# A change to a kernel

A Trainium2 kernel in raw Bass. Each change is traced through the code before it is run; then its result is given, and at the end why.

## The inputs

From the reference program:

~~~python
D_MODEL = 1024
BATCH = 1
SEQ = 512
DEPTH = 1
CHUNK = 64
Q_BLOCK = 128
EPS = 1e-6
NEG_INF = -1e30
MLA_HEADS = 8
MLA_Q_RANK = 384
MLA_KV_RANK = 256
MLA_NOPE_DIM = 64
MLA_ROPE_DIM = 32
MLA_V_DIM = 64
ROPE_BASE = 10000.0
SWA_Q_HEADS = 16
SWA_KV_HEADS = 2
SWA_GROUP = SWA_Q_HEADS // SWA_KV_HEADS
SWA_HEAD_DIM = 64
SWA_WINDOW = 128
SWA_WINDOW_CHUNKS = SWA_WINDOW // CHUNK
REL_BUCKETS = 32
REL_MAX_DIST = 128
D_FF = 2816
N_BRANCHES = 2
IN_SIZES = (MLA_Q_RANK, MLA_KV_RANK, MLA_ROPE_DIM,
            SWA_Q_HEADS * SWA_HEAD_DIM, SWA_KV_HEADS * SWA_HEAD_DIM, SWA_KV_HEADS * SWA_HEAD_DIM)
D_IN = sum(IN_SIZES)
IN_SPLIT_POINTS = tuple(int(s) for s in np.cumsum(IN_SIZES)[:-1])
MLA_OUT = MLA_HEADS * MLA_V_DIM
SWA_OUT = SWA_Q_HEADS * SWA_HEAD_DIM
kernel_name = "chunk_causal_hybrid_mla_swa_block"
_drawn_inputs = setup_inputs
def setup_inputs(seed: int = 0) -> dict:
    key = jax.random.key(seed)
    ks = jax.random.split(key, 24)
    def dense(k, fan_in, fan_out):
        return jax.random.normal(k, (DEPTH, fan_in, fan_out), jnp.float32) * fan_in ** -0.5
    def gain(k, dim):
        return 1.0 + 0.01 * jax.random.normal(k, (DEPTH, dim), jnp.float32)
    return {
        "x": jax.random.normal(ks[0], (BATCH, SEQ, D_MODEL), jnp.float32),
        "ffn1_norm": gain(ks[1], D_MODEL),
        "ffn1_w1": dense(ks[2], D_MODEL, D_FF),
        "ffn1_w3": dense(ks[3], D_MODEL, D_FF),
        "ffn1_w2": dense(ks[4], D_FF, D_MODEL),
        "mix_norm": gain(ks[5], D_MODEL),
        "w_in": dense(ks[6], D_MODEL, D_IN),
        "mla_q_norm": gain(ks[7], MLA_Q_RANK),
        "mla_w_uq": dense(ks[8], MLA_Q_RANK, MLA_HEADS * (MLA_NOPE_DIM + MLA_ROPE_DIM)),
        "mla_kv_norm": gain(ks[9], MLA_KV_RANK),
        "mla_w_ukv": dense(ks[10], MLA_KV_RANK, MLA_HEADS * (MLA_NOPE_DIM + MLA_V_DIM)),
        "rel_table": 0.5 * jax.random.normal(ks[11], (REL_BUCKETS, SWA_Q_HEADS), jnp.float32),
        "swa_sinks": 0.5 * jax.random.normal(ks[12], (DEPTH, SWA_Q_HEADS), jnp.float32),
        "w_gate": dense(ks[13], D_MODEL, N_BRANCHES * D_MODEL),
        "w_o_mla": dense(ks[14], MLA_OUT, D_MODEL),
        "w_o_swa": dense(ks[15], SWA_OUT, D_MODEL),
        "w_out": dense(ks[16], D_MODEL, D_MODEL),
        "ffn2_norm": gain(ks[17], D_MODEL),
        "ffn2_w1": dense(ks[18], D_MODEL, D_FF),
        "ffn2_w3": dense(ks[19], D_MODEL, D_FF),
        "ffn2_w2": dense(ks[20], D_FF, D_MODEL),
        "final_norm": 1.0 + 0.01 * jax.random.normal(ks[21], (D_MODEL,), jnp.float32),
    }
def setup_inputs(seed=0):
    import zlib
    import numpy as np
    out = dict(_drawn_inputs(seed))
    spreads = {}
    factors = {'ffn1_norm': 8.0,
     'mix_norm': 8.0,
     'mla_q_norm': 22.916,
     'mla_kv_norm': 25.453,
     'swa_sinks': 8.0,
     'ffn2_norm': 47.033,
     'final_norm': 30.078,
     'rel_table': 3.924}
    for name, (base, spread) in spreads.items():
        noise = np.random.default_rng([zlib.crc32(name.encode()), seed]).standard_normal(out[name].shape)
        drawn = base * np.exp(spread * noise) if base else spread * noise
        out[name] = __import__('jax').numpy.asarray(drawn.astype(out[name].dtype))
    for name, factor in factors.items():
        out[name] = (out[name] * factor).astype(out[name].dtype)
    return out
~~~

## The kernel

This version passes the check below. Parts that the changes do not touch are left out, as marked.

~~~python
import concourse.bass as bass
from concourse import mybir
from contextlib import ExitStack
import numpy as np
D, S, FF = 1024, 512, 2816
P = 128
KD = D // P
EPS = 1e-6
CHUNK = 64
NC = S // CHUNK
TT = S // P
NEG = -1e30
QR, KVR, ROPE, NOPE, VD = 384, 256, 32, 64, 64
MH = 8
SH, SKV, SD = 16, 2, 64
# ... lines 16 to 18 left out
NDIST = BAND + CHUNK - 1
PARTS = (8, 8, 6)
UNIT = 8 * P
LINE = 4 * S
STAGED, SPLIT = 4, 2
# ... lines 24 to 30 stand in the diff
UNITS = FFN2_U + FFN_UNITS
# ... lines 32 to 37 stand in the diff
W_STEPS, M_STEPS = NC * 2, MH * TT
STEPS = W_STEPS + M_STEPS
def fillers():
    def halves(kind, t):
        return [(kind, t, 0), (kind, t, 1)]
    pieces = (halves("latent", 0) + halves("latent", 1) + halves("latent", 2) + [("sum", 0, "kv"), ("kpe", 0, 0)]
              + [("latent", 3, 0), ("root", 0, "kv"), ("rest", 2, "q"), ("latent", 3, 1), ("newton", 0, "kv"),
# ... lines 45 to 52 stand in the diff
    plan = [pieces[:2]]
    for todo, steps in ((pieces[2:], W_STEPS - 3), (later, STEPS - W_STEPS + 3)):
        total, spent, at = sum(cost[p[0]] for p in todo), 0, 0
        for n in range(steps):
            plan.append([])
            while at < len(todo) and (spent + cost[todo[at][0]] / 2) * steps < total * (n + 1):
# ... lines 59 to 63 left out
def groups_by(u):
# ... lines 65 to 71 left out
    elif w < U_UK:
        g = G_LAT[w - U_LAT] + 1
# ... lines 74 to 80 stand in the diff
        g = G_OA + 2 * (w - U_OA + 1)
    else:
        g = G_OB + w - U_OB + 1
    return MIX_G + g
def used_up(kind, t, part):
    if kind == "uq":
        ends = {groups_by(MIX_U + w) - MIX_G - G_UQ - 1: w for w in range(U_UQ, U_GATE)}
        return ends.get(t)
    last = {"latent": part == 1, "uk": t == 3, "uv": t == 3, "gate": part == 1}.get(kind, False)
# ... lines 90 to 96 stand in the diff
    with ExitStack() as ctx:
        def sb(name, shape, dt=f32, scope=ctx, align=32):
            return scope.enter_context(nc.sbuf_tensor(name, shape, dt, align_bytes=align))
        def sem(name):
            return ctx.enter_context(nc.semaphore(name))
        var, rstd, corr, minus_half = (sb(n, [P, TT]) for n in ("var", "rstd", "corr", "minus_half"))
        gain = sb("gain", [P, 4 * KD + 5, 1])
        q_scale, q_minus = sb("q_scale", [P, TT]), sb("q_minus", [P, TT])
        sink = sb("sink", [P, 2, 4])
# ... lines 106 to 112 stand in the diff
        w_lo = sb("w_lo", [P, SPLIT, UNIT], f32r, align=LINE)
        x = sb("x", [P, KD, S])
        staged = sb("staged", [P, STAGED, UNIT])
        rms = sb("rms", [P, S])
# ... lines 117 to 120 left out
        rope_sb = sb("rope_sb", [P, S])
        bias = sb("bias", [P, SG // 2, SKV, BAND])
        with ExitStack() as ffn:
            h_hi = sb("h_hi", [P, max(PARTS), S], f32r, ffn, align=LINE)
            h_lo = sb("h_lo", [P, max(PARTS), S], f32r, ffn, align=LINE)
            a_rms = sb("a_rms", [P, 2, S], f32, ffn)
            silu = sb("silu", [P, 2, S], f32, ffn)
            hid = sb("hid", [P, 2, S], f32, ffn)
# ... lines 129 to 136 left out
        with ExitStack() as r:
            lat = sb("lat", [P, 5, S], f32, r)
# ... lines 139 to 143 left out
        gates = sb("gates", [P, KD, 2, S], f32, mix)
        with ExitStack() as r:
            om = sb("om", [P, 2, MH // 2, S], f32r, r, align=LINE)
        km = sb("km", [P, MH, S], f32, mix)
        qm = sb("qm", [P, MH, S], f32, mix)
        vm = sb("vm", [P, TT, MH * VD], f32, mix)
        qs = sb("qs", [P, SG // 2, NC, 2, CHUNK], f32, mix)
        vband = sb("vband", [P, NC, P], f32, mix)
        probs = sb("probs", [P, 2, S], f32, mix)
        probs_t = sb("probs_t", [P, 2, S], f32, mix)
# ... lines 154 to 165 stand in the diff
        grp_read = sem("grp_read")
        x_in = [sem(f"x_in{n}") for n in range(KD)]
        gain_in, const_in, rel_in, half_ready, table_in = (
            sem("gain_in"), sem("const_in"), sem("rel_in"), sem("half_ready"), sem("table_in"))
        first_in = [sem(f"first_in{n}") for n in range(2)]
        first_hi, first_lo, zero_made, early_in = sem("first_hi"), sem("first_lo"), sem("zero_made"), sem("early_in")
        xg_hi_done, xg_ready = sem("xg_hi_done"), sem("xg_ready")
        sq_done, acc_done, acc_clear = sem("sq_done"), sem("acc_done"), sem("acc_clear")
        ss_ready, root_ready = sem("ss_ready"), sem("root_ready")
        lat_log, lat_rooted, lat_step, lat_scaled = sem("lat_log"), sem("lat_rooted"), sem("lat_step"), sem("lat_scaled")
        q_hi_done, q_ready, rstd_step, q_scaled = sem("q_hi_done"), sem("q_ready"), sem("rstd_step"), sem("q_scaled")
        x_log, x_root, x_root_step, rms_ready = sem("x_log"), sem("x_root"), sem("x_root_step"), sem("rms_ready")
        tanh_done, silu_step, h_hi_done, h_ready = sem("tanh_done"), sem("silu_step"), sem("h_hi_done"), sem("h_ready")
# ... lines 179 to 184 stand in the diff
        den_step, swa_rden = sem("den_step"), sem("swa_rden")
        swa_probs, mla_probs = sem("swa_probs"), sem("mla_probs")
        t_ready, t_read, pv_done, o_read = sem("t_ready"), sem("t_read"), sem("pv_done"), sem("o_read")
        swa_hi_done, swa_ready = sem("swa_hi_done"), sem("swa_ready")
        om_hi_done, om_ready = sem("om_hi_done"), sem("om_ready")
        gate_tanh = sem("gate_tanh")
        sum_made, sum_hi_done, sum_ready = sem("sum_made"), sem("sum_hi_done"), sem("sum_ready")
        end_hi_done, end_lo_done = sem("end_hi_done"), sem("end_lo_done")
        end_ready, end_read, end_sq, end_acc, end_clear = (
            sem("end_ready"), sem("end_read"), sem("end_sq"), sem("end_acc"), sem("end_clear"))
        end_summed, end_root, end_step, end_rms = sem("end_summed"), sem("end_root"), sem("end_step"), sem("end_rms")
        out_scaled, out_made, out_sent = sem("out_scaled"), sem("out_made"), sem("out_sent")
# ... lines 197 to 213 left out
        def loop(eng, n, body, first=0, last=0):
            for i in range(first):
                body(i)
            if n - last - first == 1:
                body(first)
            elif n - last > first:
                with eng.Fori(first, n - last) as i:
                    body(i)
            for i in range(n - last, n):
                body(i)
# ... lines 224 to 226 left out
        def half_cols(half):
            return slice(half * HALF, (half + 1) * HALF)
# ... lines 229 to 247 left out
        def _(sp):
            def load(src, u, i=0):
                wait_past(sp, lo_done, u - STAGED + 1 + 4 * i)
                cols = int(np.prod(src.shape[1:]))
                sp.dma_start(staged[:, u % STAGED, 0:cols], src).then_inc(staged_in[u % STAGED], 16)
# ... lines 253 to 272 left out
            def first_loads():
                def x_tiles(*tiles):
                    for k in tiles:
                        sp.dma_start(x[:, k, :], x_t[:, k, :]).then_inc(x_in[k], 16)
# ... lines 277 to 286 left out
                for to, of in ((one, ones), (idn, ident)):
                    sp.dma_start(to.ap(), of).then_inc(early_in, 16)
                load(ffn1_w3[1], 3)
                for to, of in ((hot, onehot), (rel, rel_table)):
                    sp.dma_start(to.ap(), of).then_inc(rel_in, 16)
                for to, of in ((rope_sb, rope), (mask_sb, mask), (sink, sinks), (turn_sb, turn)):
                    sp.dma_start(to.ap(), of).then_inc(const_in, 16)
                sp.dma_start(rot[:, 0:KD * ROPE], w_kpe).then_inc(const_in, 16)
            ffn_loads(0, ffn1_w1, ffn1_w3, ffn1_w2)
            sp.wait_ge(rows_out, 16)
            for half in range(2):
                for pair in range(SG // 2):
                    src = bass.AP(bias_rows, (2 * pair + half) * CHUNK * NDIST + CHUNK - 1,
                                  [[NDIST - 1, CHUNK], [SG * CHUNK * NDIST, SKV], [1, BAND]])
                    sp.dma_start(bias[half * CHUNK:(half + 1) * CHUNK, pair], src).then_inc(bias_in, 16)
# ... lines 302 to 304 left out
            def tiles_of(w, first_unit):
                def body(i):
                    for j in range(4):
                        load(w[4 * i + j], MIX_U + first_unit + j, i)
                return body
            loop(sp, 2, tiles_of(w_in[7:7 + SG], U_QS))
            for t in range(5):
# ... lines 312 to 323 stand in the diff
            ffn_loads(FFN2_U, ffn2_w1, ffn2_w3, ffn2_w2)
            for half, first, end in SENT[0] + SENT[1]:
                sp.wait_ge(out_made, KD * half + end)
                sp.dma_start(out[:, first:end, half_cols(half)], x[:, first:end, half_cols(half)])\
                    .then_inc(out_sent, 16)
            sp.wait_ge(out_sent, 16 * sum(len(s) for s in SENT))
        @block.gpsimd
        def _(pool):
# ... lines 332 to 365 left out
            def send_bias_rows():
                pool.wait_ge(rel_copied, 1)
                src = rel_rows[:, :].unsqueeze(1).to_broadcast([SH, CHUNK, NDIST])
                pool.dma_start(bias_rows.ap(), src).then_inc(rows_out, 16)
# ... lines 370 to 372 left out
            pool.wait_ge(grp_ready, MIX_G)
# ... lines 374 to 380 left out
            def normalise(n):
                alone(swa_probs, n + 1)
                pool.wait_ge(swa_rden, n + 1)
                tiles = probs[:, n % 2, :].rearrange("p (t k) -> p t k", t=4)
# ... lines 385 to 391 stand in the diff
                    add_square(n, t - first)
                elif kind == "sum" and part == "q":
                    alone(root_ready, 1)
                    root(NORM_Q)
                elif kind == "kpe" and part == 1:
                    alone(kpe_ready, 1)
                    pool.wait_ge(kpe_step, 2)
                    pool.tensor_tensor(km[rope_rows, 0, :], km[rope_rows, 0, :], rot[rope_rows, :], ALU.add)\
                        .then_inc(kpe_ready, 1)
# ... lines 401 to 429 left out
        def _(act):
            act.dma_start(gain[:, :, 0], gains).then_inc(gain_in, 16)
            act.wait_ge(half_ready, 1)
            nc.scalar.activation(corr[:, :], minus_half[:, :], ACT.Copy).then_inc(table_in, 1)
            def split_hi(u, i=0):
# ... lines 435 to 438 left out
                if not (isinstance(i, int) and u + 4 * i < 2 * SPLIT):
                    act.wait_ge(grp_ready, groups_by(u - SPLIT) + 4 * i)
                nc.scalar.activation(w_hi[:, u % SPLIT, :], staged[:, u % STAGED, :], ACT.Copy).then_inc(hi_done, 1)
            def square(n, src, t, i=0):
                s = sq_base[n] + t
                nc.scalar.activation(sq[:, s % 2, :], src, ACT.Square).then_inc(sq_done, 1)
# ... lines 445 to 450 left out
            def up_tile(u, g, f, j, i):
                split_hi(u + SPLIT, i)
                act.wait_ge(grp_read, g + 1 + 4 * i)
                nc.scalar.activation(silu[:, j, :], a_rms[:, j, :], ACT.Tanh, scale=0.5).then_inc(tanh_done, 1)
                split_hi(u + 1 + SPLIT, i)
                act.wait_ge(grp_read, g + 2 + 4 * i)
                nc.scalar.activation(h_hi[:, 2 * i + j, :], hid[:, j, :], ACT.Copy).then_inc(h_hi_done, 1)
# ... lines 458 to 472 left out
            def x_norm_root(n, ahead=()):
# ... lines 474 to 476 left out
                act.wait_ge(ss_ready, X_NORMS.index(n) + 1)
                nc.scalar.activation(rms[:, :], bank[RMS_BANK][:, :], ACT.Ln, scale=1.0 / D).then_inc(x_log, 1)
# ... lines 479 to 556 left out
            def read_output(n):
                if n < W_STEPS and n % 2 == 1:
                    act.wait_ge(pv_done, n + 1)
                    nc.scalar.activation(qs[:, :, n // 2, :, :],
                                         bank[O_BANK][:, :].rearrange("p (a b c) -> p a b c", a=4, b=2),
                                         ACT.Copy).then_inc(o_read, 1)
# ... lines 563 to 567 left out
            def om_hi(pairs):
                for pair in pairs:
                    act.wait_ge(s_ready, STEPS)
                    act.wait_ge(o_read, NC + pair + 1)
                    nc.scalar.activation(om[:, 0, pair, :], qm[:, 2 * pair, :], ACT.Copy).then_inc(om_hi_done, 1)
            def filler(kind, t, part):
# ... lines 574 to 581 left out
                elif kind == "root" and part == "kv":
                    act.wait_ge(grp_read, g + G_SUM["kv"] + 1)
# ... lines 584 to 586 left out
                elif kind == "round":
                    act.wait_ge(lat_scaled, 1)
                    for k in LATENT[part][1]:
                        nc.scalar.activation(lat_hi[:, k, :], lat[:, k, :], ACT.Copy).then_inc(lat_hi_done, 1)
                elif kind == "uk":
                    act.wait_ge(grp_read, g + G_UK + t)
                    act.wait_ge(grp_ready, g + G_UK + t + 1)
                    b = filler_bank(G_UK + t)
                    nc.scalar.activation(km[0:NOPE, 2 * t, :], b[0:NOPE, :], ACT.Copy)
                    nc.scalar.activation(km[0:NOPE, 2 * t + 1, :], b[NOPE:2 * NOPE, :], ACT.Copy).then_inc(grp_read, 1)
                elif kind == "uv":
# ... lines 598 to 603 stand in the diff
                                         scale=0.5).then_inc(gate_tanh, 1)
            def split_next(pieces):
# ... lines 606 to 608 left out
            for w in range(U_LAT):
# ... lines 610 to 614 left out
                if w == 4:
                    act.wait_ge(vband_banked, 1)
                    for half in range(2):
                        nc.scalar.activation(vband[:, 4 * half:4 * half + 4, :].rearrange("p a b -> p (a b)"),
                                             bank[S_BANK + half][:, :], ACT.Copy).then_inc(vband_ready, 1)
# ... lines 620 to 637 left out
            def swa_hi(k):
                act.wait_ge(grp_ready, g + G_OA)
                nc.scalar.activation(xg_hi[:, k, :].rearrange("p (c q) -> p c q", c=NC), qs[:, k // 2, :, k % 2, :],
                                     ACT.Copy).then_inc(swa_hi_done, 1)
# ... lines 642 to 664 left out
            for half in range(HALVES):
                for k in range(KD):
# ... lines 667 to 672 left out
                    nc.scalar.activation(sq_end[:, k % 2, :], x[:, k, half_cols(half)], ACT.Square).then_inc(end_sq, 1)
# ... lines 674 to 683 left out
        def _(dve):
# ... lines 685 to 706 left out
            def query_scales():
# ... lines 708 to 721 left out
                nc.vector.tensor_scalar(q_minus[:, :], rstd[:, :], -M_SCALE, None, ALU.mult).then_inc(q_scaled, 1)
                dve.wait_ge(q_scaled, 1)
            def newton(r, sums, half_squared, step, done, signal):
                nc.vector.tensor_tensor(half_squared, r, r, ALU.mult).then_inc(step, 1)
                dve.wait_ge(step, 2 * done + 1)
                nc.vector.scalar_tensor_tensor(out=half_squared, in0=sums, scalar=-0.5 / D, in1=half_squared,
                                               op0=ALU.mult, op1=ALU.mult).then_inc(step, 1)
                dve.wait_ge(step, 2 * done + 2)
                nc.vector.scalar_tensor_tensor(out=r, in0=half_squared, scalar=1.5, in1=r, op0=ALU.add, op1=ALU.mult)\
                    .then_inc(signal, 1)
                dve.wait_ge(signal, done + 1)
            def make_rms(n):
                m = X_NORMS.index(n)
                dve.wait_ge(x_root, m + 1)
# ... lines 736 to 742 stand in the diff
                                               op0=ALU.add, op1=ALU.mult).then_inc(silu_step, 1)
                dve.wait_ge(silu_step, 2 * f + 1 + 4 * i)
                nc.vector.tensor_tensor(silu[:, j, :], silu[:, j, :], rms[:, :], ALU.mult).then_inc(silu_step, 1)
            def read_b(g, f, j, i):
# ... lines 747 to 753 stand in the diff
                finish_silu(f, j, i)
                read_b(g + 1, f, j, i)
                split_lo(u + 1 + SPLIT, i)
            def down_tiles(u, g, factor, layer, i):
# ... lines 758 to 764 stand in the diff
                        scale_lo(layer, j, i)
            def ffn_program(u, g, fb, layer, n, bring=None):
                for p, nf in enumerate(PARTS):
# ... lines 768 to 798 left out
            nc.vector.memset(rms[:, 0:WARM_COLS], 0.0).then_inc(zero_made, 1)
# ... lines 800 to 831 left out
            def relative_bias():
                dve.wait_ge(rel_banked, 1)
                nc.vector.tensor_copy(rel_rows[:, :], bank[S_BANK][0:SH, 0:NDIST]).then_inc(rel_copied, 1)
# ... lines 835 to 841 left out
            def scores(n):
# ... lines 843 to 863 left out
                else:
# ... lines 865 to 868 left out
                    nc.vector.tensor_scalar(nmax[:, n % 2, 0:1], smax[:, n % 2, 0:1], q_minus[:, i:i + 1], None,
                                            ALU.mult).then_inc(max_ready, 1)
            dsteps = [0]
            def normalise(n):
# ... lines 873 to 882 left out
                else:
# ... lines 884 to 887 left out
                    nc.vector.tensor_scalar(probs[:, n % 2, 0:keys], probs[:, n % 2, 0:keys], rden[:, n % 2, 0:1],
                                            None, ALU.mult).then_inc(mla_probs, 1)
# ... lines 890 to 894 left out
            def filler(kind, t, part):
                if kind == "latent" and part == 1:
                    gg = g + G_LAT[t]
                    dve.wait_ge(grp_ready, gg + 1)
                    nc.vector.tensor_tensor(lat[:, t, :], filler_bank(G_LAT[t])[:, :], rms[:, :], ALU.mult)\
                        .then_inc(grp_read, 1)
                elif kind == "sum" and part == "kv":
                    gg = g + G_SUM["kv"]
                    dve.wait_ge(grp_ready, gg + 1)
                    nc.vector.tensor_scalar(lat_half[:, :], filler_bank(G_SUM["kv"])[:, :], -0.5 / KVR, -0.5 * EPS,
                                            ALU.mult, ALU.add).then_inc(grp_read, 1)
# ... lines 906 to 910 left out
                elif kind == "newton":
                    dve.wait_ge(lat_rooted, 1)
                    nc.vector.tensor_tensor(root_sq[:, :], lat_root, lat_root, ALU.mult).then_inc(lat_step, 1)
                    dve.wait_ge(lat_step, 1)
                    nc.vector.tensor_tensor(root_sq[:, :], root_sq[:, :], lat_half[:, :], ALU.mult).then_inc(lat_step, 1)
                    dve.wait_ge(lat_step, 2)
                    nc.vector.scalar_tensor_tensor(out=lat_root, in0=root_sq[:, :], scalar=1.5, in1=lat_root,
                                                   op0=ALU.add, op1=ALU.mult).then_inc(lat_step, 1)
# ... lines 919 to 926 left out
                elif kind == "rest" and part == "q":
                    dve.wait_ge(q_hi_done, t - 1)
                    nc.vector.scalar_tensor_tensor(out=lat_lo[:, t, :], in0=lat[:, t, :],
                                                   scalar=gain[:, 4 * KD + t, :], in1=lat_hi[:, t, :].bitcast(f32),
                                                   op0=ALU.mult, op1=ALU.subtract).then_inc(q_ready, 1)
                elif kind == "rest":
                    for k in LATENT[part][1]:
                        dve.wait_ge(lat_hi_done, k + 1)
                        nc.vector.tensor_tensor(lat_lo[:, k, :], lat[:, k, :], lat_hi[:, k, :].bitcast(f32),
                                                ALU.subtract).then_inc(lat_ready, 1)
                elif kind == "kpe" and part == 0:
                    dve.wait_ge(grp_ready, g + G_KPE + 1)
# ... lines 939 to 945 stand in the diff
                        .then_inc(kpe_step, 1)
                    nc.vector.tensor_tensor(rot[cos_rows, :], b[sin_rows, :], rope_sb[sin_rows, :], ALU.mult)\
# ... lines 948 to 966 stand in the diff
                        .then_inc(grp_read, 1)
            def split_next(pieces):
# ... lines 969 to 971 left out
            for w in range(U_LAT):
                if w == 0:
                    split_lo(u + SPLIT)
                if w == 1:
# ... lines 976 to 979 left out
                    for h in range(SKV):
                        rows = slice(h * SD, (h + 1) * SD)
                        e = nc.vector.tensor_tensor(ks[rows, h, CHUNK:CHUNK + S], b[rows, :], rms[rows, :], ALU.mult)
                    e.then_inc(grp_read, 1)
                    dve.wait_ge(grp_ready, g + U_VS + 1)
# ... lines 985 to 990 left out
                if w >= U_QS:
                    dve.wait_ge(grp_ready, g + w + 1)
                    t = w - U_QS
                    nc.vector.scalar_tensor_tensor(out=qs[:, t // 2, :, t % 2, :],
# ... lines 995 to 997 left out
                                                   op0=ALU.mult, op1=ALU.mult).then_inc(grp_read, 1)
# ... lines 999 to 1015 left out
            for d in range(KD):
                dve.wait_ge(swa_hi_done, d + 1)
                nc.vector.tensor_tensor(xg_lo[:, d, :].rearrange("p (c q) -> p c q", c=NC), qs[:, d // 2, :, d % 2, :],
                                        xg_hi[:, d, :].bitcast(f32).rearrange("p (c q) -> p c q", c=NC),
                                        ALU.subtract).then_inc(swa_ready, 1)
# ... lines 1021 to 1027 stand in the diff
            def ob_tiles(i):
                for j in range(4):
                    k = 4 * i + j
                    split_lo(u + U_OB + j + SPLIT, i)
# ... lines 1032 to 1038 stand in the diff
                    nc.vector.tensor_tensor(gsum[:, j % 2, :], gates[:, k, 0, :], gates[:, k, 1, :], ALU.add)\
                        .then_inc(sum_made, 1)
            loop(dve, 2, ob_tiles, first=1)
            loop(dve, 2, lambda i: down_tiles(u + U_OUT, g + G_OUT, 0.5, 2, i))
# ... lines 1043 to 1049 left out
            def make_out(half, tiles):
                dve.wait_ge(out_scaled, KD * half + tiles[-1] + 1)
                for k in tiles:
                    nc.vector.tensor_tensor(x[:, k, half_cols(half)], x[:, k, half_cols(half)], rms[:, half_cols(half)],
                                            ALU.mult).then_inc(out_made, 1)
            for half in range(HALVES):
                for k in range(KD):
                    if half == 0 and k + AHEAD < KD:
# ... lines 1058 to 1064 stand in the diff
                        make_rms_end(0)
                    if half == 1 and k in OUT_0:
                        make_out(0, OUT_0[k])
# ... lines 1068 to 1070 left out
        def _(pe):
            def three(o, w_cols, u, hi, lo, start, stop):
                wh, wl = w_hi[:, u % SPLIT, w_cols], w_lo[:, u % SPLIT, w_cols]
                nc.tensor.matmul(o, wh, hi, start=start, stop=False)
                nc.tensor.matmul(o, wh, lo, start=False, stop=False)
                return nc.tensor.matmul(o, wl, hi, start=False, stop=stop)
            def unit_ready(u, i=0):
# ... lines 1078 to 1084 stand in the diff
                for k in range(nk):
                    if arrive:
                        pe.wait_ge(arrive[0], arrive[1] + k + 1)
                    last = three(o, slice(k * P, (k + 1) * P), u, *src(k), k == 0, k == nk - 1)
                last.then_inc(grp_ready, 1)
            def pair_product(u, g, src, nk, i=0, arrive=None):
                for half in range(2):
                    for j in range(2):
                        if half == 0:
                            unit_ready(u + j, i)
                            bank_free(g + j, i)
# ... lines 1096 to 1102 stand in the diff
            def from_x(k):
                return xg_hi[:, k, :], xg_lo[:, k, :]
# ... lines 1105 to 1152 left out
            def first_pair():
                for pair in range(KD // 2):
                    for j in range(2):
# ... lines 1156 to 1167 left out
                        if pair == KD // 2 - 1:
                            last.then_inc(grp_ready, 1)
# ... lines 1170 to 1174 left out
            def scores(n):
# ... lines 1176 to 1187 left out
                                                ks[:, :, c * CHUNK:c * CHUNK + BAND], start=True, stop=True)
                    last.then_inc(s_ready, 1)
# ... lines 1190 to 1196 stand in the diff
            pair_product(u, g, from_x, KD, arrive=(xg_ready, KD))
            sum_x_squares(NORM_MIX)
# ... lines 1199 to 1209 left out
            def transposes(n):
# ... lines 1211 to 1217 left out
                for t in range(4 if n < W_STEPS else m_step(n)[1] + 1):
                    to = (t % 2) * 2 + t // 2 if n < W_STEPS else t
                    last = nc.tensor.transpose(b[:, to * P:(to + 1) * P], probs[:, n % 2, t * P:(t + 1) * P], idn[:, :])
                last.then_inc(t_ready, 1)
            def swa_values(n):
# ... lines 1223 to 1226 left out
                for h in range(SKV):
                    rows = slice(h * SD, (h + 1) * SD)
# ... lines 1229 to 1231 left out
            def mla_values(n):
# ... lines 1233 to 1237 left out
                for t in range(i + 1):
                    for head in (h, h + 1):
                        rows = slice((head - h) * VD, (head - h + 1) * VD)
# ... lines 1241 to 1246 left out
            def latent(t):
                return lat_hi[:, t, :], lat_lo[:, t, :]
# ... lines 1249 to 1251 left out
            def half_product(uu, r, half):
# ... lines 1253 to 1257 left out
                if half == 1:
                    last.then_inc(grp_ready, 1)
            def filler(kind, t, part):
                if kind == "latent":
                    half_product(u + U_LAT + t, G_LAT[t], part)
                elif kind == "kpe" and part == 0:
                    o = next_bank(G_KPE)
                    pe.wait_ge(kpe_weights, 1)
                    for turn in range(2):
                        for c in range(P // ROPE):
                            k = 2 * c + turn
                            last = nc.tensor.matmul(o[c * ROPE:(c + 1) * ROPE, :], rot[:, k * ROPE:(k + 1) * ROPE],
                                                    x[:, k, :], start=turn == 0, stop=turn == 1)
                    last.then_inc(grp_ready, 1)
# ... lines 1272 to 1278 stand in the diff
                elif kind == "sum":
                    (sum_all if part == "kv" else sum_squares)(LATENT[part][0], next_bank(G_SUM[part]), grp_ready)
                elif kind == "uk":
                    unit_ready(u + U_UK)
                    o = next_bank(G_UK + t)[:, :]
                    pe.wait_ge(lat_ready, 2)
# ... lines 1285 to 1287 left out
                    last.then_inc(grp_ready, 1)
                elif kind == "uv":
                    unit_ready(u + U_UV)
                    slot = (u + U_UV) % SPLIT
# ... lines 1292 to 1297 left out
                        last = nc.tensor.matmul(o, cl, vh, start=False, stop=k == 1)
                    last.then_inc(grp_ready, 1)
# ... lines 1300 to 1310 stand in the diff
            for piece in PLAN[0][1:]:
                filler(*piece)
# ... lines 1313 to 1326 left out
            pe.wait_ge(om_ready, MH // 2)
            for d in range(KD):
                uu, gg = u + U_OA + d // 2, g + G_OA + d
                unit_ready(uu)
                if d < 2:
                    pe.wait_ge(grp_read, gg - 1)
# ... lines 1333 to 1336 left out
                last.then_inc(grp_ready, 1)
# ... lines 1338 to 1347 left out
            loop(pe, 2, ob_tiles)
            loop(pe, 2, out_tiles)
# ... lines 1350 to 1356 stand in the diff
                        pe.wait_ge(grp_read, LAST_G - 3 + n)
                    else:
# ... lines 1359 to 1387 left out
def buckets():
    half = BUCKETS // 2
# ... lines 1390 to 1392 left out
    large = exact + (np.log(np.maximum(a, 1).astype(np.float32) / np.float32(exact))
                     / np.float32(np.log(MAX_DIST / exact)) * np.float32(half - exact)).astype(np.int32)
    return np.where(n < 0, half, 0) + np.where(a < exact, a, np.minimum(large, half - 1))
def constants():
    onehot = (np.arange(BUCKETS)[:, None] == buckets()[None, :]).astype(np.float32)
# ... lines 1398 to 1410 stand in the diff
        return w.reshape(k // P, P, m // P, P).transpose(2, 1, 0, 3).reshape(m // P, P, k)
    def columns(v):
# ... lines 1413 to 1419 stand in the diff
    q_cols = w_in[:, q0:k0].reshape(D, SH, SD)[:, heads].reshape(D, SH * SD)
# ... lines 1421 to 1428 stand in the diff
    gate = tiles(a["w_gate"][0]).reshape(2, KD, P, D).transpose(1, 0, 2, 3)
    oa = tiles(a["w_o_mla"][0]).reshape(4, 2, P, 4 * P).transpose(0, 2, 1, 3)
    ob = a["w_o_swa"][0].reshape(SH, SD, D)[heads].reshape(SH * SD, D)
    gains = np.concatenate([columns(a[k].reshape(-1)) for k in
                            ("ffn1_norm", "mix_norm", "ffn2_norm", "final_norm", "mla_kv_norm", "mla_q_norm")], axis=1)
    head = np.arange(SH).reshape(SKV, 2, 2, 2).transpose(3, 1, 2, 0).reshape(2, 2, 4)
    sinks = np.repeat(a["swa_sinks"][0][head], CHUNK, axis=0)
    out = dict(x_t=a["x"][0].T.reshape(KD, P, S).transpose(1, 0, 2), gains=gains)
    for n in (1, 2):
# ... lines 1438 to 1444 stand in the diff
    return out
def kernel(**inputs):
# ... lines 1447 to 1459 left out
~~~

## The check

Each version is built for the chip and then run in the instruction-level simulator with its race detector on. The run must end, and the outputs must be finite and agree with the reference within bounds. A version can fail by a data race, a semaphore race, a deadlock, NaN or inf, wrong values, a read of memory that it has not written, or a refusal by the build. The simulator fills memory that was never written with NaN and refuses most reads of bytes that still belong to an earlier tile.

## Change 1, to the kernel above

~~~diff
--- before.py
+++ after.py
@@ -24,7 +24,7 @@
 U_KS, U_VS, U_QS, U_LAT, U_UK, U_UV, U_UQ, U_GATE, U_OA, U_OB, U_OUT, U_MIX = (
     0, 1, 2, 10, 15, 16, 17, 20, 36, 40, 48, 56)
 G_QS, G_LAT, G_SUM, G_KPE, G_TURN, G_UK, G_UV, G_UQ, G_GATE, G_OA, G_OB, G_OUT, G_MIX = (
-    2, (10, 11, 12, 15, 17), {"kv": 13, "q": 22}, 14, 16, 18, 23, 27, 35, 51, 59, 67, 75)
+    2, (10, 11, 12, 15, 17), {"kv": 13, "q": 22}, 14, 16, 18, 23, 27, 33, 49, 57, 65, 73)
 FFN_UNITS = 2 * sum(PARTS) + KD * len(PARTS)
 MIX_U = MIX_G = FFN_UNITS
 FFN2_U, FFN2_G = MIX_U + U_MIX, MIX_G + G_MIX
@@ -32,6 +32,8 @@
 LAST_F = PARTS[-1]
 LAST_U, LAST_G = UNITS - KD, FFN2_G + FFN_UNITS - KD
 HALVES, HALF = 2, S // 2
+BANK_TURN = (2 - MIX_G - G_OA) % 4
+Q_ROPE, Q_NOPE = (0, 3), (1, 2, 4, 5)
 AHEAD = 4
 FIRST = ((0, 4), (4, 8))
 WARM, WARM_COLS = 7, 256
@@ -45,8 +47,8 @@
                  ("kpe", 0, 1), ("latent", 4, 0), ("scale", 0, "kv"), ("rest", 3, "q"), ("round", 0, "kv"),
                  ("rest", 0, "kv"), ("latent", 4, 1), ("rest", 4, "q"), ("uk", 0, 0), ("uk", 1, 0), ("uk", 2, 0),
                  ("uk", 3, 0), ("sum", 0, "q"), ("uv", 0, 0), ("root", 0, "q"), ("uv", 1, 0), ("uv", 2, 0),
-                 ("uv", 3, 0), ("uq", 0, 0)])
-    later = [("uq", h, 0) for h in range(1, MH)]
+                 ("uv", 3, 0), ("uq", 0, 0), ("uq", 1, 0)])
+    later = [("uq", t, 0) for t in range(2, 6)]
     for t in range(2 * KD - 1):
         later += halves("gate", t)
     cost = dict(latent=12, kpe=6, sum=4, root=3, newton=3, scale=1, round=0, rest=2, uk=8, uv=7, uq=10, gate=12)
@@ -74,7 +76,7 @@
     elif w < U_UQ:
         g = {U_UK: G_UK + 4, U_UV: G_UV + 4}[w]
     elif w < U_GATE:
-        g = G_UQ + (8 * (w - U_UQ) + 7) // 3 + 1
+        g = G_UQ + 2 * (w - U_UQ + 1)
     elif w < U_OA:
         g = G_GATE + w - U_GATE + 1
     elif w < U_OB:
@@ -90,7 +92,7 @@
     return {"latent": U_LAT + t, "uk": U_UK, "uv": U_UV, "gate": U_GATE + t}[kind] if last else None
 def trunk_layer(nc, x_t, gains, ffn1_w1, ffn1_w3, ffn1_w2, ffn2_w1, ffn2_w3, ffn2_w2, w_in, w_kpe, w_uk,
                 w_uv, w_uq, w_gate, w_oa, w_ob, w_out, rel_table, sinks, ident, ones, turn, onehot, rope,
-                mask, out):
+                rope_2, mask, out):
     f32, f32r = mybir.dt.float32, mybir.dt.float32r
     ALU, ACT, AX = mybir.AluOpType, mybir.ActivationFunctionType, mybir.AxisListType
     bias_rows = nc.dram_tensor("bias_rows", [SH, CHUNK, NDIST], f32)
@@ -106,7 +108,6 @@
         smax, nmax, den, rden, sinkd = (sb(n, [P, 2, 4]) for n in ("smax", "nmax", "den", "rden", "sinkd"))
         idn = sb("idn", [P, P])
         one = sb("one", [P, P])
-        turn_sb = sb("turn_sb", [P, 2 * ROPE])
         xg_hi = sb("xg_hi", [P, KD, S], f32r, align=LINE)
         xg_lo = sb("xg_lo", [P, KD, S], f32r, align=LINE)
         w_hi = sb("w_hi", [P, SPLIT, UNIT], f32r, align=LINE)
@@ -154,12 +155,15 @@
         rot = sb("rot", [P, S], f32, mix)
         mask_sb = sb("mask_sb", [P, P])
         ks = sb("ks", [P, SKV, CHUNK + S], f32, mix)
+        turn_sb = sb("turn_sb", [P, P])
         vs_t = probs[:, :, :].rearrange("p a b -> p (a b)")[:, 0:CHUNK + S]
         gsum = probs
         bank = [ctx.enter_context(nc.psum_tensor(f"bank{b}", [P, S], f32)) for b in range(8)]
         O_BANK, S_BANK, T_BANK, RMS_BANK = 2, 4, 6, 6
         def filler_bank(r):
             return bank[(3, 0, 1)[(r - G_LAT[0]) % 3]]
+        def group_bank(n):
+            return bank[(n + (BANK_TURN if n >= MIX_G + G_OA else 0)) % 4]
         staged_in = [sem(f"staged_in{n}") for n in range(STAGED)]
         hi_done, lo_done = sem("hi_done"), sem("lo_done")
         grp_ready = sem("grp_ready")
@@ -179,6 +183,7 @@
         rel_banked, rel_copied, rows_out, bias_in = sem("rel_banked"), sem("rel_copied"), sem("rows_out"), sem("bias_in")
         lat_hi_done, lat_ready = sem("lat_hi_done"), sem("lat_ready")
         kpe_step, kpe_ready, kpe_spread, ks_clear = sem("kpe_step"), sem("kpe_ready"), sem("kpe_spread"), sem("ks_clear")
+        rope_in, q_spread = sem("rope_in"), [sem(f"q_spread{n}") for n in range(MH // 2)]
         kpe_weights = sem("kpe_weights")
         vband_banked, vband_ready = sem("vband_banked"), sem("vband_ready")
         s_ready, s_step, max_ready, exp_done = sem("s_ready"), sem("s_step"), sem("max_ready"), sem("exp_done")
@@ -312,12 +317,28 @@
                 load(w_in[t], u + U_LAT + t)
             load(w_uk, u + U_UK)
             load(w_uv, u + U_UV)
-            for t in range(3):
+            load(w_uq[0], u + U_UQ)
+            sp.wait_ge(lat_ready, 2)
+            sp.dma_start(lat[:, 0, :], rope_2).then_inc(rope_in, 16)
+            for t in (1, 2):
                 load(w_uq[t], u + U_UQ + t)
-            sp.wait_ge(kpe_ready, 2)
+            sp.wait_ge(kpe_ready, 1)
             sp.dma_start(km[NOPE:P, 1:MH, :], km[NOPE:P, 0:1, :].to_broadcast([P - NOPE, MH - 1, S]))\
                 .then_inc(kpe_spread, 16)
-            loop(sp, 4, tiles_of(w_gate, U_GATE))
+            def spread_query(n):
+                sp.wait_ge(grp_read, MIX_G + G_UQ + Q_ROPE[n] + 1)
+                for j in range(4):
+                    rows, sin_cos = slice(j * ROPE, (j + 1) * ROPE), 1 + 2 * n if j < 2 else 2 + 2 * n
+                    for to, slot in ((NOPE + ROPE, sin_cos), (NOPE, 3 + 4 * n - sin_cos)):
+                        sp.dma_start(qm[to:to + ROPE, 4 * n + j, :], lat[rows, slot, :])\
+                            .then_inc(q_spread[2 * n + j // 2], 16)
+            for t in range(3):
+                load(w_gate[t], u + U_GATE + t)
+            spread_query(0)
+            load(w_gate[3], u + U_GATE + 3)
+            spread_query(1)
+            with sp.Fori(1, 4) as i:
+                tiles_of(w_gate, U_GATE)(i)
             loop(sp, 1, tiles_of(w_oa, U_OA))
             loop(sp, 2, tiles_of(w_ob, U_OB))
             loop(sp, 2, tiles_of(w_out, U_OUT))
@@ -385,7 +406,7 @@
                 pool.tensor_tensor(tiles, tiles, rden[:, n % 2, :].unsqueeze(2).to_broadcast([P, 4, P]), ALU.mult)\
                     .then_inc(swa_probs, 1)
             def filler(kind, t, part):
-                rope_rows = slice(NOPE, NOPE + ROPE)
+                rope_rows = slice(NOPE, P)
                 if kind == "latent" and part == 1:
                     n, first = (NORM_KV, 0) if t < 2 else (NORM_Q, 2)
                     alone(acc_done, sq_base[n] + t - first + 1)
@@ -598,6 +619,12 @@
                     act.wait_ge(grp_read, g + G_UV + t)
                     act.wait_ge(grp_ready, g + G_UV + t + 1)
                     nc.scalar.activation(vm[:, t, :], filler_bank(G_UV + t)[:, :], ACT.Copy).then_inc(grp_read, 1)
+                elif kind == "uq" and t in Q_NOPE:
+                    act.wait_ge(grp_read, g + G_UQ + t)
+                    act.wait_ge(grp_ready, g + G_UQ + t + 1)
+                    b, h = filler_bank(G_UQ + t), 2 * Q_NOPE.index(t)
+                    nc.scalar.activation(qm[0:NOPE, h, :], b[0:NOPE, :], ACT.Copy)
+                    nc.scalar.activation(qm[0:NOPE, h + 1, :], b[NOPE:P, :], ACT.Copy).then_inc(grp_read, 1)
                 elif kind == "gate" and part == 1:
                     act.wait_ge(grp_read, g + G_GATE + t + 1)
                     nc.scalar.activation(gates[:, t // 2, t % 2, :], gates[:, t // 2, t % 2, :], ACT.Tanh,
@@ -736,7 +763,7 @@
                 newton(rms[:, :], bank[RMS_BANK][:, :], root_sq[:, :], x_root_step, m, rms_ready)
             def read_a(g, j, i):
                 dve.wait_ge(grp_ready, g + 1 + 4 * i)
-                nc.vector.tensor_tensor(a_rms[:, j, :], bank[g % 4][:, :], rms[:, :], ALU.mult).then_inc(grp_read, 1)
+                nc.vector.tensor_tensor(a_rms[:, j, :], group_bank(g)[:, :], rms[:, :], ALU.mult).then_inc(grp_read, 1)
             def finish_silu(f, j, i):
                 dve.wait_ge(tanh_done, f + 1 + 2 * i)
                 nc.vector.scalar_tensor_tensor(out=silu[:, j, :], in0=silu[:, j, :], scalar=1.0, in1=a_rms[:, j, :],
@@ -747,7 +774,7 @@
                 dve.wait_ge(grp_ready, g + 1 + 4 * i)
                 dve.wait_ge(silu_step, 2 * f + 2 + 4 * i)
                 wait_past(dve, h_ready, f - 1 + 2 * i)
-                nc.vector.tensor_tensor(hid[:, j, :], bank[g % 4][:, :], silu[:, j, :], ALU.mult).then_inc(grp_read, 1)
+                nc.vector.tensor_tensor(hid[:, j, :], group_bank(g)[:, :], silu[:, j, :], ALU.mult).then_inc(grp_read, 1)
             def up_tile(u, g, f, j, i):
                 read_a(g, j, i)
                 split_lo(u + SPLIT, i)
@@ -758,7 +785,7 @@
                 for j in range(4):
                     k = 4 * i + j
                     dve.wait_ge(grp_ready, g + j + 1 + 4 * i)
-                    nc.vector.scalar_tensor_tensor(out=x[:, k, :], in0=bank[(g + j) % 4][:, :], scalar=factor,
+                    nc.vector.scalar_tensor_tensor(out=x[:, k, :], in0=group_bank(g + j)[:, :], scalar=factor,
                                                    in1=x[:, k, :], op0=ALU.mult, op1=ALU.add).then_inc(grp_read, 1)
                     split_lo(u + j + SPLIT, i)
                     if layer is not None:
@@ -939,7 +966,7 @@
                     nc.vector.tensor_tensor(rot[:, :], filler_bank(G_KPE)[:, :], rms[:, :], ALU.mult)\
                         .then_inc(grp_read, 1)
                 elif kind == "kpe":
-                    cos_rows, sin_rows = slice(NOPE, NOPE + ROPE), slice(NOPE + ROPE, P)
+                    cos_rows, sin_rows = slice(NOPE, P), slice(0, NOPE)
                     b = filler_bank(G_TURN)
                     dve.wait_ge(grp_ready, g + G_TURN + 1)
                     nc.vector.tensor_tensor(km[cos_rows, 0, :], b[cos_rows, :], rope_sb[cos_rows, :], ALU.mult)\
@@ -948,19 +975,17 @@
                         .then_inc(kpe_step, 1)
                     dve.wait_ge(kpe_step, 2)
                     dve.sem_inc(grp_read, 1)
-                elif kind == "uk":
-                    if t == 0:
-                        dve.wait_ge(kpe_ready, 1)
-                        nc.vector.tensor_copy(km[NOPE + ROPE:P, 0, :], km[NOPE:NOPE + ROPE, 0, :])\
-                            .then_inc(kpe_ready, 1)
-                elif kind == "uq":
+                elif kind == "uq" and t in Q_ROPE:
+                    b, slot = filler_bank(G_UQ + t), 1 + 2 * Q_ROPE.index(t)
+                    dve.wait_ge(rope_in, 16)
+                    dve.wait_ge(grp_read, g + G_UQ + t)
                     dve.wait_ge(grp_ready, g + G_UQ + t + 1)
-                    if t == 0:
-                        dve.wait_ge(grp_read, g + G_UQ)
-                    nc.vector.tensor_tensor(qm[:, t, :], filler_bank(G_UQ + t)[:, :], rope_sb[:, :], ALU.mult)\
-                        .then_inc(grp_read, 1)
+                    nc.vector.tensor_tensor(lat[:, slot, :], b[:, :], rope_sb[:, :], ALU.mult)
+                    nc.vector.tensor_tensor(lat[:, slot + 1, :], b[:, :], lat[:, 0, :], ALU.mult).then_inc(grp_read, 1)
                 elif kind == "gate" and part == 1:
                     gg = g + G_GATE + t
+                    if t == 0:
+                        dve.wait_ge(grp_read, gg)
                     dve.wait_ge(grp_ready, gg + 1)
                     nc.vector.tensor_tensor(gates[:, t // 2, t % 2, :], filler_bank(G_GATE + t)[:, :], rms[:, :],
                                             ALU.mult)\
@@ -1021,7 +1046,7 @@
                 dve.wait_ge(gate_tanh, 2 * d + 1)
                 dve.wait_ge(grp_ready, g + G_OA + d + 1)
                 nc.vector.scalar_tensor_tensor(out=gates[:, d, 0, :], in0=gates[:, d, 0, :], scalar=1.0,
-                                               in1=bank[(g + G_OA + d) % 4][:, :], op0=ALU.add, op1=ALU.mult)\
+                                               in1=group_bank(g + G_OA + d)[:, :], op0=ALU.add, op1=ALU.mult)\
                     .then_inc(grp_read, 1)
                 if d % 2 == 1:
                     split_lo(u + U_OA + d // 2 + SPLIT)
@@ -1032,7 +1057,7 @@
                     dve.wait_ge(gate_tanh, 2 * KD)
                     dve.wait_ge(grp_ready, g + G_OB + j + 1 + 4 * i)
                     nc.vector.scalar_tensor_tensor(out=gates[:, k, 1, :], in0=gates[:, k, 1, :], scalar=1.0,
-                                                   in1=bank[(g + G_OB + j) % 4][:, :], op0=ALU.add, op1=ALU.mult)\
+                                                   in1=group_bank(g + G_OB + j)[:, :], op0=ALU.add, op1=ALU.mult)\
                         .then_inc(grp_read, 1)
                     dve.wait_ge(grp_read, g + G_OB + j + 1 + 4 * i)
                     wait_past(dve, sum_ready, j - 1 + 4 * i)
@@ -1058,7 +1083,7 @@
                         end_split(k + AHEAD)
                     n = KD * half + k
                     dve.wait_ge(end_ready, n + 1)
-                    nc.vector.scalar_tensor_tensor(out=x[:, k, half_cols(half)], in0=bank[(LAST_G + n) % 4][:, 0:HALF],
+                    nc.vector.scalar_tensor_tensor(out=x[:, k, half_cols(half)], in0=group_bank(LAST_G + n)[:, 0:HALF],
                                                    scalar=0.25, in1=x[:, k, half_cols(half)],
                                                    op0=ALU.mult, op1=ALU.add).then_inc(end_read, 1)
                     if half == 1 and k == 3:
@@ -1078,7 +1103,7 @@
                 pe.wait_ge(lo_done, u + 1 + 4 * i)
             def bank_free(g, i=0):
                 wait_past(pe, grp_read, g - 3 + 4 * i)
-                return bank[g % 4]
+                return group_bank(g)
             def product(u, g, src, nk, i=0, arrive=None):
                 unit_ready(u, i)
                 o = bank_free(g, i)[:, :]
@@ -1096,7 +1121,7 @@
                         for k in range(half * nk // 2, (half + 1) * nk // 2):
                             if arrive and j == 0:
                                 pe.wait_ge(arrive[0], arrive[1] + k + 1)
-                            last = three(bank[(g + j) % 4][:, :], slice(k * P, (k + 1) * P), u + j, *src(k),
+                            last = three(group_bank(g + j)[:, :], slice(k * P, (k + 1) * P), u + j, *src(k),
                                          k == 0, k == nk - 1)
                         if half == 1:
                             last.then_inc(grp_ready, 1)
@@ -1190,7 +1215,8 @@
                 else:
                     h, i = m_step(n)
                     if i == 0:
-                        pe.wait_ge(grp_read, g + G_UQ + h + 1)
+                        pe.wait_ge(grp_read, g + G_UQ + Q_NOPE[h // 2] + 1)
+                        pe.wait_ge(q_spread[h // 2], 16 * 4)
                         pe.wait_ge(kpe_spread, 16)
                     nc.tensor.matmul(b[:, 0:query_keys(i)], qm[:, h, norm_rows(i)], km[:, h, 0:query_keys(i)],
                                      start=True, stop=True).then_inc(s_ready, 1)
@@ -1272,7 +1298,7 @@
                 elif kind == "kpe":
                     o = next_bank(G_TURN)
                     pe.wait_ge(grp_read, g + G_KPE + 1)
-                    nc.tensor.matmul(o[NOPE:P, :], turn_sb[:, :], rot[:, :], start=True, stop=True)\
+                    nc.tensor.matmul(o[:, :], turn_sb[:, :], rot[:, :], start=True, stop=True)\
                         .then_inc(grp_ready, 1)
                 elif kind == "gate":
                     half_product(u + U_GATE + t, G_GATE + t, part)
@@ -1300,11 +1326,11 @@
                 elif kind == "uq":
                     o = next_bank(G_UQ + t)[:, :]
                     pe.wait_ge(q_ready, 3)
+                    unit_ready(u + U_UQ + t // 2)
                     for k in range(3):
-                        tile = 3 * t + k
-                        unit_ready(u + U_UQ + tile // 8)
-                        last = three(o, slice((tile % 8) * P, (tile % 8 + 1) * P), u + U_UQ + tile // 8,
-                                     *latent(2 + k), k == 0, k == 2)
+                        tile = t % 2 * 3 + k
+                        last = three(o, slice(tile * P, (tile + 1) * P), u + U_UQ + t // 2, *latent(2 + k),
+                                     k == 0, k == 2)
                     last.then_inc(grp_ready, 1)
             filler(*PLAN[0][0])
             scores(1)
@@ -1350,7 +1376,7 @@
             ffn_program(FFN2_U, FFN2_G, sum(PARTS), 2, NORM_X2)
             def end_product(half, k, tiles=range(LAST_F)):
                 n = KD * half + k
-                o = bank[(LAST_G + n) % 4][:, 0:HALF]
+                o = group_bank(LAST_G + n)[:, 0:HALF]
                 if tiles[0] == 0:
                     pe.wait_ge(lo_done, LAST_U + k + 1)
                     if n < 4:
@@ -1398,13 +1424,15 @@
     inv = np.float32(10000.0) ** (-np.arange(0, ROPE, 2, dtype=np.float32) / np.float32(ROPE))
     ang = inv[:, None] * np.arange(S, dtype=np.float32)[None, :]
     cos, sin = np.cos(ang), np.sin(ang)
-    rope = np.concatenate([np.ones((NOPE, S)), cos, cos, -sin, sin]).astype(np.float32)
+    cos, sin = np.concatenate([cos, cos] * 2), np.concatenate([sin, -sin] * 2)
+    rope, rope_2 = (np.concatenate(rows).astype(np.float32) for rows in ((sin, cos), (cos, sin)))
     mask = np.zeros((P, P), np.float32)
     mask[:CHUNK, CHUNK:] = NEG
     half = np.eye(ROPE, dtype=np.float32)
-    turn = np.tile(np.concatenate([half, np.roll(half, ROPE // 2, axis=1)], axis=1), (P // ROPE, 1))
+    other = np.roll(half, ROPE // 2, axis=1)
+    turn = np.tile(np.concatenate([-other, half, half, other], axis=1), (P // ROPE, 1))
     return dict(ident=np.eye(P, dtype=np.float32), ones=np.ones((P, P), np.float32), turn=turn, onehot=onehot,
-                rope=rope, mask=mask)
+                rope=rope, rope_2=rope_2, mask=mask)
 def lay_out(a):
     def tiles(w):
         k, m = w.shape
@@ -1413,7 +1441,6 @@
         return v.reshape(-1, P).T
     w_in, w_uq, w_ukv = a["w_in"][0], a["mla_w_uq"][0], a["mla_w_ukv"][0]
     kv0 = QR + KVR
-    swap = np.concatenate([np.arange(ROPE // 2, ROPE), np.arange(ROPE // 2)])
     q0 = kv0 + ROPE
     k0 = q0 + SH * SD
     heads = np.arange(SH).reshape(SKV, SG).T.reshape(-1)
@@ -1421,8 +1448,12 @@
     big = np.concatenate([w_in[:, QR:kv0], w_in[:, 0:QR], w_in[:, k0:], q_cols], axis=1)
     kpe = w_in[:, kv0:q0]
     uq = w_uq.reshape(QR, MH, NOPE + ROPE)
-    uq = np.concatenate([uq, uq[:, :, NOPE + swap]], axis=2)
-    uq = uq.reshape(3, P, MH, P).transpose(2, 0, 1, 3).reshape(3, 8, P, P).transpose(0, 2, 1, 3)
+    uq_rope, uq_nope = (v.reshape(QR, -1, P) for v in (uq[:, :, NOPE:], uq[:, :, :NOPE]))
+    uq = [None] * 6
+    for at, v in ((Q_ROPE, uq_rope), (Q_NOPE, uq_nope)):
+        for n, t in enumerate(at):
+            uq[t] = v[:, n]
+    uq = np.stack(uq).reshape(3, 2, 3, P, P).transpose(0, 3, 1, 2, 4)
     ukv = w_ukv.reshape(KVR, MH, NOPE + VD)
     uk = tiles(ukv[:, :, :NOPE].reshape(KVR, MH * NOPE))
     uv = ukv[:, :, NOPE:].reshape(2, P, MH * VD).transpose(1, 0, 2)
@@ -1438,7 +1469,7 @@
         for w in ("w1", "w3", "w2"):
             out[f"ffn{n}_{w}"] = tiles(a[f"ffn{n}_{w}"][0])
     out.update(w_in=tiles(big), w_kpe=kpe.reshape(KD, P, ROPE).transpose(1, 0, 2).reshape(P, -1),
-               w_uk=uk.transpose(1, 0, 2).reshape(P, -1), w_uv=uv.reshape(P, -1), w_uq=uq.reshape(3, P, UNIT),
+               w_uk=uk.transpose(1, 0, 2).reshape(P, -1), w_uv=uv.reshape(P, -1), w_uq=uq.reshape(3, P, 6 * P),
                w_gate=gate.reshape(16, P, D), w_oa=oa.reshape(4, P, UNIT), w_ob=tiles(ob), w_out=tiles(a["w_out"][0]),
                rel_table=a["rel_table"], sinks=sinks)
     out.update(constants())
~~~

### Trace

1. The hunks, in the diff's order.
- G table: UQ has 6 groups, not 8; gate 33, OA 49, OB 57, OUT 65, MIX 73.
- `BANK_TURN`, `Q_ROPE`, `Q_NOPE`; plans with uq 0..5; `groups_by` for uq.
- Signature gains `rope_2`; `turn_sb` becomes [P,P] and moves after `ks`.
- `group_bank`; semaphores `rope_in`, `q_spread[4]`.
- SP: rope_2 into `lat[:, 0]`; `kpe_ready` wait 1; `spread_query` from `lat` into `qm`; gate loads partly unrolled.
- Pool: `rope_rows` is 64:128.
- ACT: nope rows of `qm`.
- DVE: `bank[..%4]` becomes `group_bank`; kpe rows; the uk copy is removed; uq writes `lat` slots 1..4; gate 0 gets a wait.
- PE: same bank function, scores waits, full-height turn, uq tiles.
- Host: rope, turn and w_uq layouts.

2. Counts. FFN_UNITS = 2*22 + 8*3 = 68, so MIX_G = 68. 27+6 = 33, 33+16 = 49, 49+8 = 57, 65, 73: consistent. `used_up("uq", t)` has keys 1, 3, 5 for units 17, 18, 19, and PE reads `U_UQ + t // 2`: the same map. Plan: uq 0 and 1 in the first list, 2..5 in `later`. This closes.

3. Banks. BANK_TURN = (2-68-49)%4 = 1. Group 117 (OA 0) is on bank 118%4 = 2, then 3, 0, 1. The last gates are r = 46, 47, 48, on filler banks 3, 0, 1. Is bank 2, the O bank, free for OA 0? PE has `pe.wait_ge(om_ready, MH // 2)`, and `om_hi` waits for `o_read` of every pair, which covers it. OA 1 on bank 3 waits `grp_read` >= gg-1 = 117, so every gate group is read. OA 2 and 3 follow that wait in PE order. From there on the map is a fixed rotation, and a distance of 4 means the same bank; the end products start at LAST_G = 201, bank 2, by the same function. The OA and OB lines of PE are partly left out and nothing is claimed of them.

4. The units for uq load 768 of 1024 columns. Does the split read unwritten bytes? Slot 85%4 = 1 held full units before, so columns 768..1023 are old written data, and PE indexes at most (5+1)*128 = 768. It closes.

5. Key values. `turn` = [-other, half, half, other]: PSUM rows 0:32 = -swap k, 32:64 = k, 64:96 = k, 96:128 = swap k. With rope = (sin, -sin, sin, -sin; cos), km rows 64:96 = (k1c - k2s, k2c + k1s) = (r1, r2), and rows 96:128 = (k2c + k1s, k1c - k2s) = (r2, r1). The query needs cos rows at 64 and (q1s, -q2s) at 96. Slot 1 = q*rope has sin for heads 0 and 1 and cos for heads 2 and 3; slot 2 = q*rope_2 is the opposite. For j = 0, n = 0: row 96 from slot 1, row 64 from slot 3-1 = 2. For j = 2: row 96 from slot 2, row 64 from slot 1. For n = 1: slots 3 and 4, with 7 - sin_cos giving the other. The dot product is (q1c - q2s)r1 + (q2c + q1s)r2, which is right.

6. kpe signals. The Pool add now covers all 64 rows and increments `kpe_ready` once; SP waits 1 and the DVE copy that gave the second count is gone. `kpe_step` 2 still orders Pool behind DVE. The DVE operands `b[0:64]` and `rope_sb[0:64]` with output at 64 have one PSUM and one SBUF input, so there is no pair of SBUF inputs in different quadrants.

7. Filling `lat`. SP waits `lat_ready` 2, after DVE's kv rest read slots 0 and 1, itself behind ACT's `lat_hi_done`. DVE waits `rope_in` 16 before uq. Slots 2..4 are rewritten after `rest` for q: PE waits `q_ready` 3 before the uq products and DVE waits `grp_ready` behind them, and each rest is behind `q_hi_done`; uq 0 lies after `("rest", 4, "q")`. SP reads slots 1 and 2 only after `grp_read` passes uq 0, slots 3 and 4 after uq 3. The filling side closes.

8. `grp_read` handover. uq 0 DVE, 1 and 2 ACT, 3 DVE, 4 and 5 ACT, gate 0 DVE. ACT waits `g + G_UQ + t`, DVE waits the same for t = 0 and 3, and gate 0 waits `gg` = 68+33. Each value is reached by ordered increments.

9. `q_spread`. Per n, j < 2 gives four increments of 16 on index 2n and j >= 2 four on 2n+1: 64 each, matching `16 * 4`, a full count. Scores also wait for the Q_NOPE group.

10. Who reuses `lat` afterwards? Its allocation is `with ExitStack() as r: lat = sb("lat", [P, 5, S], f32, r)`, followed outside that block by `gates = sb("gates", [P, KD, 2, S], f32, mix)`. The scope r is closed before `gates` is taken, the same form as `om` under `km`. A few lines between are left out; unless they take at least 10 KiB that stays allocated, `gates` falls on `lat`. With equal bases, gates piece t (2 KiB) is `lat` slot t: piece 0 over rope_2, pieces 1 and 2 over the slots of heads 0..3, pieces 3 and 4 over those of heads 4..7. Formerly `lat` was dead by then.

11. Does anything order the DMA reads of slots 1 and 2 before DVE writes gates piece 1? DVE's gate branch waits `grp_ready` gg+1, and for t = 0 also `grp_read` gg, which counts bank readers only, not the spread. The only waits on `q_spread` are PE's in `scores`, at i = 0, for index h//2. Index 1 is waited for at head 2. Four steps a head put head 2 at step 16+8 = 24.
The later list costs 4*10 + 30*12 = 400 over 35 steps from step 13, about 11.4 a step. Gate 1 part 1 ends at 40+48 = 88, near the 8th step, about step 20. Its write thus comes before the PE wait on `q_spread[1]`, even allowing a few steps of score lookahead.

12. Could the SP queue order it? w_gate[1] and w_gate[2] are issued before `spread_query(0)`, so their `staged_in` says nothing of the spread. The Trainium skill's "DMA: Bandwidth & Descriptors" also states that two DMAs on one queue have no completion order and only the full semaphore count does. For n = 1: gate 3 ends at 40+96 = 136, about step 24 or 25, while `q_spread[2]` is waited for at head 4, step 32. The same gap appears again. The DMAs are issued early and will usually finish first, so values may come out right, but no semaphore path says so.

13. Piece 0 over rope_2: the DVE reads of slot 0 in uq 3 are counted in the `grp_read` gg that gate 0 waits for, and the rope_2 DMA was waited for. That closes.

14. `turn_sb` has the default scope ctx and lies beside `mask_sb`, past the mix tensors, which exceed the ffn scope; its early load has the same standing as `mask_sb`. `turn_sb` itself grows by 256 bytes.

15. Deadlock. SP waits for uq 3 read before loading w_gate[4]. uq 3 needs unit 18, loaded earlier, and w_gate[3] needs unit 19 split, which needs uq 1 only. No cycle.

16. Weighing. Arithmetic, counts and banks close. The open fault is the `lat` bytes read by the `spread_query` DMAs and overwritten by DVE's `gates` pieces 1..4, with no wait on `q_spread` between. It rests on `gates` taking `lat`'s space, which the scope form shows but the omitted lines could alter. The forecast is a data race.

Verdict before the run: it fails with a data race (chance of passing: 32 in 100).

### Result

The version failed with a data race.

~~~text
RaceCondition: Single-core race (core 0)
WRITE(gates) without proper synchronization with prior op READ(lat) that updates q_spread1 to 32, but this WRITE only waited on q_spread1 >= 0. The prior op is SDMA packets on HWDGE queue of SP (qSPDynamicHW) engines 0,1,2,3,4,5,6,7,8,9,10,11,12,13,14,15 (#125 on engine 0).
Prior Instruction I-449 :  SP DMACopy out=[dt.float32@qm_set+263168:[[4096, 32], [1, 512]]] in=[dt.float32@lat_set+164352:[[2560, 32], [1, 512]]] queue=qSPDynamicHW mode=Copy oob_is_err=True cce_op=AluOpType.bypass single_packet=False ant_dge_precooked=False  update:S[q_spread1]+=16
Current Instruction I-3993 : DVE TensorTensor wait:S[grp_ready]>=103 out=[dt.float32@gates_set+512:[[8192, 128], [1, 512]]] in=[dt.float32@bank3_set:[[512, 128], [1, 512]], dt.float32@rms_set:[[512, 128], [1, 512]]] op=AluOpType.mult  update:S[grp_read]++1
~~~

## Trying a fix

Step 11 found it: I-449 is the head 2 copy of `lat` slot 1 in `spread_query(0)`, and I-3993 is DVE's gates piece 1, with `q_spread1` unwaited. A repair needs DVE waits for full counts, here and for pieces 3 and 4.

~~~diff
--- before.py
+++ after.py
@@ -987,4 +987,7 @@
                     if t == 0:
                         dve.wait_ge(grp_read, gg)
+                    if t in (1, 3):
+                        for n in (t - 1, t):
+                            dve.wait_ge(q_spread[n], 16 * 4)
                     dve.wait_ge(grp_ready, gg + 1)
                     nc.vector.tensor_tensor(gates[:, t // 2, t % 2, :], filler_bank(G_GATE + t)[:, :], rms[:, :],
~~~

Each of slots 1 and 2 is read under `q_spread[0]` and `q_spread[1]`, slots 3 and 4 under the other two; each semaphore ends at 64, so both waits are full counts and cover pieces 2 and 4 by DVE order. No cycle appears: SP needs only uq reads and earlier splits, which precede these gates. The remaining risk is a later fault in the changed banks or a left-out line. Chance of passing: 86 in 100.

The patched version passed the check.

The pass confirms that full-count waits on all four `q_spread` semaphores close the gap; the patched version was not run on a chip. It is a cure, but "A repair needs" in the try is too strong: the message shows only the wait on `q_spread[1]` at t = 1 to be missing. PE waits for `q_spread[0]` in `scores` at head 0, step 16, which by the plan is ahead of gate 1, so that order was already there unless the left-out step loop differs. "SP needs only uq reads and earlier splits" omits `sp.wait_ge(lat_ready, 2)` and `sp.wait_ge(kpe_ready, 1)`; where splits fall was partly a guess at left-out lines.

## Why change 1 failed

The deciding rule is on the Trainium skill's DMA page: of the values of a DMA's semaphore, only the full count shows that the DMA has finished. Nothing ordered DVE's gates piece 1 behind the full count of `q_spread[1]`. Before the change, the printed uq branch wrote `qm` directly and no printed DMA read `lat`; its last printed readers, the `rest` pieces, were covered by `q_ready` 3, which PE waited for before the uq products, and DVE waited for `grp_ready` behind them. On a chip, gate values could reach `qm`, though likely seldom; not run.

The trace in hindsight. Steps 10 and 11 decided it: the closed scope of `lat`, then DVE's missing wait. On step 11's "over 35 steps from step 13": the plan holds one entry plus W_STEPS - 3 = 13, so the later list starts at plan index 14. The plan has 49 entries for 48 steps and PE runs `PLAN[0]` ahead of them, so index 14 is step 13 if step n runs `PLAN[n + 1]`; the loop itself is left out. Gate 1 part 1 then falls at step 13+7 = 20, or 21 if counted by index, and either is before 24.

Step 10 rested on left-out lines between the two allocations; the message settles that the bytes overlap. The second gap, slots 3 and 4, is claimed in step 12, and the message does not name it. Step 12 leaves out that within one ring a later packet's write comes after an earlier packet's read. `w_gate[4]` is issued behind `spread_query(1)` on the same queue; if it uses every engine that those copies use, and the left-out `split_next` takes its unit before gate 3, its full count already covers those reads. No run tested the waits at t = 3 alone, so the need for them is not shown. Step 16's "with no wait on `q_spread` between" is too wide, since by the plan PE's wait for `q_spread[0]` lies between. Step 14's placement of `turn_sb` rested on left-out tensors; the simulator raised no objection to it in the patched version.

To carry over. When a change gives a scratch tensor from a closed allocation scope a new, later reader, above all a DMA, find the tensors allocated later over those bytes and check that every write to those bytes is ordered after that reader. For a DMA that SP issued and a write by a compute engine this takes its full semaphore count, waited for by the writer or by an engine that the writer then waits for; the full count of a later DMA also serves where that DMA writes behind the reader in every ring that the reader uses.
